# A change to a kernel

A Trainium2 kernel in raw Bass. Each change is traced through the code before it is run; then its result is given, and at the end why.

## The inputs

From the reference program:

~~~python
D_MODEL = 1024
BATCH = 1
SEQ = 256
DEPTH = 1
HEAD_DIM = 64
RMS_EPS = 1e-6
NEG_INF = -1e30
ATTN_SCALE = HEAD_DIM ** -0.5
POOL_WIDTH = 512
POOL_GROUPS = 4
POOL_GROUP_DIM = POOL_WIDTH // POOL_GROUPS
POOL_WINDOWS = (2, 4, 8, 16)
SWA_Q_HEADS = 8
SWA_KV_HEADS = 2
SWA_GROUP = SWA_Q_HEADS // SWA_KV_HEADS
SWA_WINDOW = 128
SWA_BLOCK = 128
SWA_WIDTH = SWA_Q_HEADS * HEAD_DIM
SWA_KV_WIDTH = SWA_KV_HEADS * HEAD_DIM
MOBA_HEADS = 8
MOBA_BLOCK = 256
MOBA_TOPK = 3
MOBA_Q_CHUNK = 64
MOBA_WIDTH = MOBA_HEADS * HEAD_DIM
N_BRANCH = 3
IN_SIZES = (POOL_WIDTH, POOL_WIDTH,
            SWA_WIDTH, SWA_KV_WIDTH, SWA_KV_WIDTH, SWA_WIDTH,
            MOBA_WIDTH, MOBA_WIDTH, MOBA_WIDTH, MOBA_WIDTH,
            N_BRANCH * D_MODEL)
IN_WIDTH = sum(IN_SIZES)
N_FOX_HEADS = 8
N_SB_HEADS = 8
FOX_WIDTH = N_FOX_HEADS * HEAD_DIM
SB_WIDTH = N_SB_HEADS * HEAD_DIM
N_GROUPS = 4
EXPERTS_PER_GROUP = 4
N_EXPERTS = N_GROUPS * EXPERTS_PER_GROUP
TOP_K_EXPERTS = 2
N_MOD = 6
def setup_inputs(seed=0):
    out = dict(first_inputs(seed))
    for name, value in second_inputs(seed + 1).items():
        if name != "x":
            out[name + "_2"] = value
    return out
def setup_inputs(seed=0):
    import zlib
    import numpy as np
    out = dict(_drawn_inputs(seed))
    spreads = {}
    factors = {'sink_logits': 8.0,
     'ada_b_2': 3.33,
     'norm1_g_2': 8.0,
     'b_forget_2': 8.0,
     'norm2_g_2': 5.529,
     'router_group_b_2': 8.0,
     'router_expert_b_2': 8.0,
     'final_g_2': 2.802}
    for name, (base, spread) in spreads.items():
        noise = np.random.default_rng([zlib.crc32(name.encode()), seed]).standard_normal(out[name].shape)
        drawn = base * np.exp(spread * noise) if base else spread * noise
        out[name] = jnp.asarray(drawn.astype(out[name].dtype))
    for name, factor in factors.items():
        out[name] = (out[name] * factor).astype(out[name].dtype)
    return out
~~~

## The kernel

This version passes the check below. Parts that the changes do not touch are left out, as marked.

~~~python
from contextlib import ExitStack
import numpy as np
import concourse.bass as bass
from concourse import mybir
F32 = mybir.dt.float32
F32R = mybir.dt.float32r
I32 = mybir.dt.int32
ALU = mybir.AluOpType
ACT = mybir.ActivationFunctionType
X = mybir.AxisListType.X
LN_EXP, SILU_SET = "natural_log_exp_and_others", "silu_and_others"
P = 128
T = 256
TT = T // P
D = 1024
KD = D // P
HD = 64
W512 = 512
# ... lines 19 to 25 left out
SLOTS = 64
# ... lines 27 to 31 left out
SPLIT = 4
POOL_FROM = 1
FIRST = ("cv",)
PIECES = (1, 0, 2, 3)
ADA_EARLY = 8
IN1 = dict(ax=0, az=512, bq=1024, bkv=1536, bz=1792, cq=2304, ck=2816, cv=3328, cz=3840, gate=4352)
IN2 = dict(qa=0, ka=512, va=1024, fa=1536, qb=1544, kb=2056, vb=2568, gate=3080)
VEC = {}
# ... lines 40 to 42 left out
    VEC[_name] = slice(_at, _at + _n)
    _at += _n
N_VEC = _at
CON = {}
# ... lines 47 to 69 left out
def plan():
    steps = []
    unit = lambda *u: steps.append(("unit",) + u)
    def unit_and_heads(u, n):
        if n == 2:
            steps.append(("begin",) + u)
            heads(todo)
        unit(*u)
# ... lines 78 to 87 stand in the diff
        if ada_due:
            unit("mod", ada_due.pop(0))
        if ada and not mod_only:
# ... lines 91 to 106 left out
    for name in ("cz", "bz", "az", "ax", "cq", "ck"):
        unit("fm", name, 0)
        unit("fm", name, 1)
        if name in ("ax", "ck"):
            some_ada()
# ... lines 112 to 119 stand in the diff
    for n, (u, entering) in enumerate(seq):
        unit_and_heads(u, entering)
# ... lines 122 to 131 stand in the diff
            some_ada()
    assert not todo
    steps += [("sigmoid", 16), ("y_split", "b"), ("fa_split",), ("y_split_low", "b")]
# ... lines 135 to 173 left out
            some_ada()
    some_ada(mod_only=True)
    unit("fa",)
# ... lines 177 to 184 stand in the diff
           (("proj", "f", 0, 1), 1), (("proj", "f", 1, 0), 0), (("proj", "f", 1, 1), 0)]
    for u, n in seq:
        unit_and_heads(u, n)
# ... lines 188 to 218 left out
    split = []
    for s in steps:
        split += [c for c in chunk_of(s) if c[0] != "ada" and c not in split]
    places, before = [], {}
# ... lines 223 to 231 left out
    for m, (place, first_use) in enumerate(places):
        if split[m] == FIRST:
            continue
        for i, q in enumerate(PIECES):
            at = min([place + i * (first_use - place) // (2 * SPLIT)] + [p for p, _ in places[m + 1:m + 2]])
# ... lines 237 to 240 left out
    steps = [x for i, s in enumerate(steps) for x in before.get(i, []) + [s]]
# ... lines 242 to 277 left out
def last_reader(chunk, first=False):
# ... lines 279 to 288 left out
    return slots, loads, uses, sorted((at, s) for s, at in enumerate(free))
SLOTS_OF_CHUNKS, LOADS_OF_SLOT, DENSE_LOADS, SLOTS_LEFT = place_chunks()
# ... lines 291 to 302 left out
def two_block_kernel(nc, a, out):
# ... lines 304 to 308 left out
    with ExitStack() as ctx:
        def sb(name, shape, dt=F32):
            return ctx.enter_context(nc.sbuf_tensor(name, shape, dt))
        def sem(name):
            return ctx.enter_context(nc.semaphore(name))
        rounded = {}
        def two_names(name, shape):
            at = -(-nc.sbuf_base // 32) * 32
            t = sb(name, shape)
# ... lines 318 to 332 stand in the diff
        probT = attn[:, 2:4, :]
        stat = sb("stat", [P, 10, 9])
        hstat = sb("hstat", [P, 2, 12])
        mod = sb("mod", [P, 2 * N_MOD, 4])
        aff = sb("aff", [P, 2, KD])
        c_wide = sb("c_wide", [P, KD, 32])
# ... lines 339 to 345 stand in the diff
        xn = gate_tm[:, 0]
# ... lines 347 to 352 stand in the diff
        fm4 = lambda at: work[:, at:at + 1024].rearrange("p (n t) -> p n t", n=4)
        y_high = dict(c=fm4(0), b=fm4(1024), a=fm4(2048), f=fm4(0), s=fm4(1024))
        y_low = {br: mixed[:, i] for br, i in dict(c=0, b=1, a=2, f=0, s=1).items()}
# ... lines 356 to 359 left out
        qm, km, vm, qs = fm4(0), fm4(1024), tm2(2048), fm4(3072)
        kb2, vb2 = gates[:, 16:20, :], gates[:, 20:24, :].rearrange("p k t -> p (k t)").rearrange("p (t n) -> p t n", t=TT)
        kvs = work[:, 4096:4608]
        soft = mixed[:, 2, 0:3, :].rearrange("p k t -> p (k t)").rearrange("p (b n) -> p b n", b=2)
# ... lines 364 to 376 left out
        unit_bank, o_bank, score_bank, trans_bank = bank[0:3], bank[3], bank[4:6], bank[6:8]
        out_bank = bank[0:4]
        gu_bank, x_bank = bank[4:6], bank[6:8]
        cs = lambda name: con[:, CON[name]]
        ident, ones = cs("ident"), cs("ones")
        x_loaded = [sem(f"x_loaded{t}") for t in range(TT)]
        ident_loaded = sem("ident_loaded")
        con_loaded = sem("con_loaded")
# ... lines 385 to 416 left out
        scores_done = sem("scores_done")
        scores_masked = sem("scores_masked")
        max_ready = sem("max_ready")
        exp_done = sem("exp_done")
        probs_ready = sem("probs_ready")
        pt_done = sem("pt_done")
        stick_ready = sem("stick_ready")
        pt_evicted = sem("pt_evicted")
        o_done = sem("o_done")
        o_evicted = sem("o_evicted")
# ... lines 427 to 432 stand in the diff
        sel_ready = sem("sel_ready")
        rounds_ready = sem("rounds_ready")
        dve_chain = sem("dve_chain")
# ... lines 436 to 460 left out
        def evicted(u):
            return (act_evicted if evictor(u) == "act" else dve_evicted), evict_count(u)
# ... lines 463 to 505 left out
        def _(sp):
# ... lines 507 to 516 left out
            first = slot(FIRST).rearrange("p (k n) -> p k n", n=W512)
            for q in pieces(FIRST):
                rows = slice(q * KD // SPLIT, (q + 1) * KD // SPLIT)
                sp.dma_start(first[:, rows, :], chunk_source(FIRST)[:, rows, :]).then_inc(first_loaded[q], 16)
            for n, c in enumerate(CHUNKS):
# ... lines 522 to 525 left out
                at, last_use = SLOTS_OF_CHUNKS[n]
# ... lines 527 to 604 left out
        def _(pe):
# ... lines 606 to 621 left out
            def unit(n, u, halves):
# ... lines 623 to 690 left out
                elif kind == "proj":
                    _, br, t, half = u
# ... lines 693 to 698 left out
                elif kind == "mT":
                    _, blk, t, half = u
                    pe.wait_ge(*evicted(("proj", "a" if blk == 1 else "s", t, half)))
# ... lines 702 to 704 left out
                elif kind == "wout":
                    _, blk, t, half = u
                    w = parts(("wout", blk, half), W512)
                    pe.wait_ge(*evicted(("mT", blk, t, 1)))
# ... lines 709 to 712 left out
                elif kind == "FT":
                    pe.wait_ge(fox_ready, 1)
# ... lines 715 to 717 left out
                elif kind == "logit":
                    t = u[1]
                    for k in range(KD):
                        if k % 4 == 0:
                            pe.wait_ge(*evicted(("hT", 2, t, k // 4)))
# ... lines 723 to 735 left out
            def operands(h):
                if h < 8:
# ... lines 738 to 800 stand in the diff
                                        skip_group_check=True)
            rank_bank = (len(UNITS) - 1) % 3
            EARLY_RESIDUALS = [i for i in range(4) if i != rank_bank][-2:]
            n, begun = 0, False
            for s in STEPS:
                if s == ("unit", "rank"):
                    pe.wait_ge(o_evicted, 16)
                    pe.wait_ge(act_evicted, evict_count([u for u in UNITS if evictor(u) == "act"][-1]))
                    pe.wait_ge(*evicted(("logit", 1)))
# ... lines 810 to 911 left out
        def _(act_e):
            links = [0]
            def link(ins):
                links[0] += 1
                ins.then_inc(act_chain, 1)
                act_e.wait_ge(act_chain, links[0])
# ... lines 918 to 1005 left out
            def probs(h):
                s = score[:, h % 2, :]
                if h < 24:
                    st = hstat[:, h % 2, :]
                    act_e.wait_ge(max_ready, h + 1)
                    if 8 <= h < 16:
                        nc.scalar.activation(st[:, 4:6], st[:, 0:2], ACT.Exp, bias=vec[:, VEC["sink"]][:, h - 8:h - 7])
                    nc.scalar.activation(s[:, 0:P], s[:, 0:P], ACT.Exp, bias=st[:, 0:1], accum_out=st[:, 2:3])
                    nc.scalar.activation(s[:, P:384], s[:, P:384], ACT.Exp, bias=st[:, 1:2], accum_out=st[:, 3:4])\
                      .then_inc(exp_done, 1)
                else:
                    z = soft[:, h % 2, :]
                    act_e.wait_ge(scores_masked, h + 1)
                    if h >= 26:
                        act_e.wait_ge(pt_done, h - 1)
                    else:
                        act_e.wait_ge(unit_done, UNITS.index(("proj", "a", 1, 1)) + 1)
                    link(nc.scalar.activation(z, s, ACT.Abs))
                    link(nc.scalar.activation(z, z, ACT.Exp, scale=-1.0))
                    nc.scalar.activation(z, z, ACT.Ln, bias=1.0).then_inc(exp_done, 1)
# ... lines 1026 to 1032 stand in the diff
                else:
                    act_e.wait_ge(stick_ready, h - 23)
                    nc.scalar.activation(probT[:, h % 2, :], score[:, h % 2, :], ACT.Exp).then_inc(pt_evicted, 1)
            def sigmoid(first_tile):
                block = 2 if first_tile < 16 and gates_made[0] >= 3 else 1
                units = [u for u in UNITS if u[0] == "tm" and u[1] in [f"{'gh'[block - 1]}{first_tile // 4 + i}" for i in range(2)]]
# ... lines 1039 to 1045 left out
            def split(c, q):
# ... lines 1047 to 1054 left out
                nc.scalar.activation(as_rounded(high(c)[:, piece]), src[:, piece], ACT.Copy).then_inc(chunk_hi, 1)
            def y_split(br):
                if br == "a":
                    act_e.wait_ge(*evicted(("mix", 1)))
                act_e.wait_ge(o_evicted, dict(a=4, c=4, b=8, f=12, s=16)[br])
                nc.scalar.activation(as_rounded(y_high[br]), y_low[br], ACT.Copy).then_inc(y_hi, 1)
            def load_final_g(i):
                if i == 0:
# ... lines 1063 to 1069 stand in the diff
                act_e.wait_ge(small_loaded, 16 * 3)
                nc.scalar.activation(as_rounded(fa_hi[:, :, :]), fa_w[:, :, :], ACT.Copy).then_inc(fa_hi_ready, 1)
            def logf():
# ... lines 1073 to 1075 left out
                nc.scalar.activation(fox[:, 1, :], fox[:, 2, :], ACT.Ln, bias=1.0).then_inc(fox_log, 1)
            n = 0
            for s in STEPS:
                if s[0] == "unit":
                    unit(n, s[1:])
                    n += 1
                elif s[0] == "norm":
# ... lines 1083 to 1092 stand in the diff
                    act_e.wait_ge(group_shifted, 1)
                    nc.scalar.activation(rt[:, 100:140], rt[:, 100:140], ACT.Exp).then_inc(group_exp, 1)
            def xg_half(it):
# ... lines 1096 to 1105 left out
            with act_e.Fori(0, rounds) as r:
                with act_e.Fori(0, PAIRS) as pair:
                    it = r * PAIRS + pair
                    for e in range(2):
                        act_e.wait_ge(gu_done, it * 2 + e + 1)
                        nc.scalar.activation(sil[HD:P, e, :], gu_bank[e][0:HD, :], ACT.Silu).then_inc(silu_done, 1)
# ... lines 1112 to 1116 left out
                    for half in range(2):
# ... lines 1118 to 1123 left out
                        nc.scalar.activation(as_rounded(y_high_pair[:, cols]), y_pair[:, cols], ACT.Copy).then_inc(y_high_ready, 1)
# ... lines 1125 to 1127 left out
        def _(pool_e):
            for s in STEPS:
                if s[0] == "split" and not low_on_dve(*s[1:]):
                    _, c, q = s
# ... lines 1132 to 1136 left out
        def _(dve):
            v = nc.vector
            links = [0]
            def link(ins):
                links[0] += 1
                ins.then_inc(dve_chain, 1)
                dve.wait_ge(dve_chain, links[0])
            dve.wait_ge(c_exp, 1)
            link(v.tensor_scalar(c_tmp[:, 1, :], c_tmp[:, 0, :], 1.0, None, ALU.add))
            link(v.reciprocal(c_tmp[:, 0, :], c_tmp[:, 1, :]))
# ... lines 1147 to 1153 stand in the diff
                dve.wait_ge(half_sumsq_ready, HALF_NORMS.index((n, t)) + 1)
                v.tensor_scalar(s[:, 8:9], s[:, 6:7], 1.0 / D, EPS, ALU.mult, ALU.add).then_inc(half_mean_ready, 1)
            def norm(n, t):
# ... lines 1157 to 1163 left out
                v.tensor_scalar(s[:, 1:2], s[:, 0:1], 1.0 / D, eps, ALU.mult, ALU.add).then_inc(ms_ready, 1)
# ... lines 1165 to 1178 left out
                else:
# ... lines 1180 to 1186 left out
                    v.tensor_scalar(xn[:, t, :], x_res[:, t, :], rstd, None, ALU.mult).then_inc(xn_ready, 1)
            def unit(n, u):
# ... lines 1189 to 1202 left out
                if kind == "hT" and u[1] == 0:
                    _, _, t, half = u
                    rows, cols = slice(4 * half, 4 * half + 4), slice(t * P, (t + 1) * P)
                    last = v.tensor_tensor(as_rounded(hT_lo[:, rows, cols]), b.rearrange("p (k t) -> p k t", k=4),
                                           was_rounded(hT[:, rows, cols]), ALU.subtract)
                elif kind == "hT":
                    _, norm_i, t, half = u
# ... lines 1210 to 1220 left out
                    if norm_i == 1:
                        link(last)
                        rows = slice(4 * half, 4 * half + 4), slice(t * P, (t + 1) * P)
                        last = v.tensor_tensor(as_rounded(hT_lo[:, rows[0], rows[1]]), hT_lo[:, rows[0], rows[1]],
                                               was_rounded(hT[:, rows[0], rows[1]]), ALU.subtract)
                elif kind == "mT":
                    _, blk, t, half = u
# ... lines 1228 to 1242 left out
                elif kind == "mod":
                    c = u[1]
                    if c // 2 in (2, 5):
                        dve.wait_ge(gate_rows_loaded, 16)
                        row = gate_rows[:, c // 2 == 5, (c % 2) * W512:(c % 2 + 1) * W512]
# ... lines 1248 to 1251 left out
                elif kind == "proj":
                    _, br, t, half = u
                    place = dict(c=2, b=1, a=0, f=0, s=1)
                    at = lambda br: gate_tm[:, place[br], t, half * W512:(half + 1) * W512]
# ... lines 1256 to 1261 left out
                elif kind == "wout":
                    _, blk, t, half = u
# ... lines 1264 to 1266 left out
                    else:
                        dve.wait_ge(dve_evicted, evict_count(u) - 1)
                        link(v.tensor_tensor(tmp, b[:, :], gate_rows[:, 0, half * W512:(half + 1) * W512], ALU.mult))
                        last = v.tensor_tensor(x, x, tmp, ALU.add)
                elif kind == "logit":
# ... lines 1272 to 1278 stand in the diff
                    pos = rt[:, 300:336].rearrange("p (t e) -> p t e", t=TT)
                    sel = rt[:, 0:32].rearrange("p (t e) -> p t e", t=TT)
                    link(v.scalar_tensor_tensor(pos[:, :, 0:16], b[:, 0:32].rearrange("p (t e) -> p t e", t=TT), 1.0,
# ... lines 1282 to 1286 left out
            def pool():
                dve.wait_ge(*evicted(("fm", "ax", 1)))
# ... lines 1289 to 1302 left out
            def split_low(c, q):
# ... lines 1304 to 1307 left out
            def y_split_low(br):
                dve.wait_ge(y_hi, Y_SPLITS.index(br) + 1)
                v.tensor_tensor(as_rounded(y_low[br]), y_low[br], was_rounded(y_high[br]), ALU.subtract).then_inc(y_split_done, 1)
            def fa_split():
                dve.wait_ge(fa_hi_ready, 1)
                v.tensor_tensor(as_rounded(fa_w[:, :, :]), fa_w[:, :, :], was_rounded(fa_hi[:, :, :]), ALU.subtract).then_inc(fa_split_done, 1)
            def mods(i):
                c = (2, 8)[i]
                dve.wait_ge(*evicted(("mod", c + 1)))
# ... lines 1317 to 1329 stand in the diff
                    else:
                        dve.wait_ge(pt_evicted, h - 1)
                mask = cs("mask_causal" if h < 8 or 16 <= h < 24 else "mask_swa" if h < 16 else "mask_strict")
                if 16 <= h < 24:
                    v.scalar_tensor_tensor(s[:, 0:P], b[:, 0:P], foxT[:, 0, h - 16:h - 15], mask[:, 0:P], ALU.add, ALU.add)
                    v.scalar_tensor_tensor(s[:, P:384], b[:, P:384], foxT[:, 1, h - 16:h - 15], mask[:, P:384], ALU.add, ALU.add)\
# ... lines 1336 to 1374 stand in the diff
            def logf():
                dve.wait_ge(fox_log, 1)
# ... lines 1377 to 1382 stand in the diff
                more = rt[:, scratch:scratch + 16 * n].rearrange("p (n i j) -> p n i j", n=n, i=4)
                same = rt[:, scratch + 16 * n:scratch + 32 * n].rearrange("p (n i j) -> p n i j", n=n, i=4)
                tie = cs("tie").rearrange("p (i j) -> p i j", i=4).unsqueeze(1).to_broadcast([P, n, 4, 4])
                v.tensor_tensor(more, other, own, ALU.is_gt)
                link(v.tensor_tensor(same, other, own, ALU.is_equal))
                link(v.tensor_tensor(same, same, tie, ALU.mult))
# ... lines 1389 to 1395 stand in the diff
            def route():
                dve.wait_ge(*evicted(("logit", 1)))
                fours = TT + TT * 4
# ... lines 1399 to 1413 left out
                v.tensor_tensor(sel, two, top.unsqueeze(2).to_broadcast([P, 8, 4]), ALU.mult).then_inc(sel_ready, 1)
# ... lines 1415 to 1430 left out
            def slots():
                dve.wait_ge(*evicted(("rank",)))
# ... lines 1433 to 1438 left out
                v.tensor_scalar(n_rounds[:, :], r[:, 3:4], 1.0, None, ALU.add).then_inc(rounds_ready, 1)
# ... lines 1440 to 1442 left out
            def columns(ap, pair):
                return ap[:, :, bass.ds(pair * 2, 2)].unsqueeze(3).to_broadcast([P, TT, 2, SLOTS])
            n = 0
            for s in STEPS:
# ... lines 1447 to 1454 stand in the diff
                for k in range(4, KD):
                    last = v.tensor_scalar(xg[:, k, :], x_bank[1][:, (k - 4) * P:(k - 3) * P], aff[:, 1, k:k + 1],
                                           mod[:, 7, k - 4:k - 3], ALU.mult, ALU.add)
# ... lines 1458 to 1460 left out
            def combined(it, pair, first=False):
# ... lines 1462 to 1464 left out
                v.tensor_tensor(combine, onehot, columns(comb, pair), ALU.mult).then_inc(combine_ready, 1)
            def slots_turned(it, odd):
                dve.wait_ge(combT_done, it + 1)
                turned = x_bank[0][:, 0:T]
                for e in range(2):
                    v.tensor_reduce(weight[HD:P, e:e + 1], turned[e * SLOTS:(e + 1) * SLOTS, :], X, ALU.add)
                v.tensor_scalar(as_rounded(slotT[odd]), turned, 0.0, None, ALU.not_equal).then_inc(slotT_ready, 1)
# ... lines 1472 to 1477 left out
            v.tensor_copy(as_rounded(y_high_pair), y_pair).then_inc(y_high_ready, 2)
            dve.wait_ge(y_high_ready, 2)
            v.tensor_tensor(as_rounded(y_pair), y_pair, was_rounded(y_high_pair), ALU.subtract).then_inc(y_ready, 2)
            def expert_pair(it, pair, odd):
                dve.wait_ge(gather_done, it * 2 + 2)
                dve.wait_ge(combine_ready, it + 1)
                v.tensor_tensor(onehot, iota, columns(pos, pair + 1), ALU.is_equal).then_inc(onehot_ready, 1)
                combined(it + 1, pair + 1)
                for e in range(2):
                    dve.wait_ge(silu_done, it * 2 + e + 1)
                    v.scalar_tensor_tensor(act[e * SLOTS:(e + 1) * SLOTS, :], sil[HD:P, e, :], weight[HD:P, e:e + 1],
                                           gu_bank[e][HD:P, :], ALU.mult, ALU.mult).then_inc(act_ready, 1)
# ... lines 1490 to 1492 left out
                for e in range(2):
                    dve.wait_ge(down_done, it * 2 + e + 1)
                    rows = slice(e * SLOTS, (e + 1) * SLOTS)
# ... lines 1496 to 1505 left out
            with dve.Fori(0, rounds) as r:
# ... lines 1507 to 1510 left out
                v.tensor_scalar(pos, pos, -float(SLOTS), None, ALU.add).then_inc(pos_moved, 1)
                dve.wait_ge(pos_moved, r + 1)
            for t in range(TT):
                norm(4, t)
def by_partition(w):
    return np.ascontiguousarray(w.reshape(-1, P, w.shape[1]).transpose(1, 0, 2).reshape(P, -1))
# ... lines 1517 to 1530 stand in the diff
    else:
        w, at = ((inp["w_in"], IN1["gate"]) if c[0][0] == "g" else (inp["w_in_2"], IN2["gate"]))
        at += W512 * int(c[0][1])
    return w[0][:, at:at + W512]
def kernel(**inputs):
    import concourse.bacc as bacc
    from concourse.bass_utils import run_bass_kernel_spmd
    inp = {k: np.asarray(v) for k, v in inputs.items()}
    columns = lambda v: v.reshape(-1, P).T
    rows = lambda v: np.broadcast_to(v.reshape(1, -1), (P, v.size))
    forget = np.zeros((P, 1), np.float32)
    forget[0:8, 0] = inp["b_forget_2"][0]
# ... lines 1543 to 1549 stand in the diff
    arrays["chunks"] = np.stack([by_partition(chunk_weights(inp, c)) for c in WIDE_CHUNKS])
    arrays["w_bkv"] = by_partition(chunk_weights(inp, ("bkv",)))
    for n in ("expert_w_gate_2", "expert_w_up_2", "expert_w_down_2"):
# ... lines 1553 to 1567 left out
~~~

## The check

Each version is built for the chip and then run in the instruction-level simulator with its race detector on. The run must end, and the outputs must be finite and agree with the reference within bounds. A version can fail by a data race, a semaphore race, a deadlock, NaN or inf, wrong values, a read of memory that it has not written, or a refusal by the build. The simulator fills memory that was never written with NaN and refuses most reads of bytes that still belong to an earlier tile.

## Change 1, to the kernel above

~~~diff
--- before.py
+++ after.py
@@ -78,10 +78,14 @@
         heads(todo, min(n, 1))
     def heads(todo, n=1):
         for _ in range(n):
-            h = todo.pop(0)
-            for kind, g in (("S", h), ("T", h - 1), ("V", h - 2)):
-                if first <= g < last:
-                    steps.append((kind, g))
+            steps.extend(todo.pop(0))
+    def pairs_of_heads(first):
+        turns = [[("S", first), ("P", first)], []]
+        for p in range(first, first + 8):
+            more = p + 1 < first + 8
+            turns.append([("S", p + 1)] * more + [("T", p)] + [("P", p + 1)] * more)
+            turns.append([("V", p)])
+        return turns
     ada = list(range(2 * N_MOD))
     ada_due = []
     def some_ada(mod_only=False):
@@ -112,8 +116,7 @@
         if name == "ax":
             steps.append(("pool",))
     steps.append(("load_final_g", 0))
-    first, last = 0, 16
-    todo = list(range(0, 18))
+    todo = pairs_of_heads(0)
     seq = [(("fm", "bq", 0), 1), (("fm", "bq", 1), 1), (("bkv",), 1), (("mix", 0), 0), (("mix", 1), 0)]
     seq += [(("tm", f"g{i}", t), 2 if (i, t) in ((2, 0), (3, 0), (0, 0)) else 1) for i in (4, 5, 2, 3, 0, 1) for t in range(TT)]
     low_due = None
@@ -122,10 +125,10 @@
         if low_due:
             steps.append(("y_split_low", low_due))
             low_due = None
-        if n == 10:
+        if n == 11:
             steps.append(("y_split", "c"))
             low_due = "c"
-        if n == 11:
+        if n == 12:
             steps.append(("y_split", "a"))
             low_due = "a"
         if u in (("bkv",), ("tm", "g5", 1), ("tm", "g3", 1)):
@@ -177,8 +180,7 @@
     steps.append(("logf",))
     unit("fm", "qb", 0)
     unit("FT",)
-    first, last = 16, 32
-    todo = list(range(16, 34))
+    todo = pairs_of_heads(8)
     seq = [(("fm", "qb", 1), 1), (("fm", "kb", 0), 1), (("fm", "kb", 1), 2), (("tm", "h0", 0), 1),
            (("tm", "h0", 1), 2), (("tm", "h1", 0), 1), (("tm", "h1", 1), 2), (("tm", "h2", 0), 1),
            (("tm", "h2", 1), 2), (("tm", "h3", 0), 1), (("tm", "h3", 1), 2), (("proj", "f", 0, 0), 1),
@@ -318,15 +320,15 @@
             rounded[name] = nc.alloc_sbuf_tensor_at(name + "_rounded", shape, F32R, offset=at)
             return t
         shared = dict(hT=[P, KD, T], work=[P, 6656], mixed=[P, 3, 4, T],
-                      gates=[P, 24, T], fa_w=[P, KD, 8], fa_hi=[P, KD, 8], x_res=[P, TT, D])
+                      gates=[P, 24, T], fa_w=[P, KD, 8], fa_hi=[P, KD, 8], x_res=[P, TT, D],
+                      sig=[P, 2, W512], fox_pick=[104, 8])
         ring = [two_names(f"ring{i}", [P, CHUNK]) for i in range(RING + 2)]
-        hT, work, mixed, gates, fa_w, fa_hi, x_res = (two_names(n, shape) for n, shape in shared.items())
+        hT, work, mixed, gates, fa_w, fa_hi, x_res, sig, fox_pick = (two_names(n, shape) for n, shape in shared.items())
         as_rounded = lambda ap: bass.AP(rounded[ap.tensor.name], ap.offset, ap.ap)
         was_rounded = lambda ap: as_rounded(ap).bitcast(F32)
         con = sb("con", [P, N_CON])
         vec = sb("vec", [P, N_VEC])
         gate_rows = sb("gate_rows", [P, 2, D])
-        sig = sb("sig", [P, 2, W512])
         ada_acc = sb("ada_acc", [P, W512])
         attn = sb("attn", [P, 4, 384])
         score = attn[:, 0:2, :]
@@ -339,7 +341,6 @@
         c_tmp = sb("c_tmp", [P, 2, KD])
         pw = sb("pw", [P, 4, P])
         rt_w = sb("rt_w", [P, KD, 20])
-        fox_neg_ident = sb("fox_neg_ident", [8, 8])
         foxT = sb("foxT", [P, TT, 8])
         n_rounds = sb("n_rounds", [P, 1], I32)
         gate_tm = gates[:, :, :].rearrange("p k t -> p (k t)").rearrange("p (b t f) -> p b t f", b=3, t=TT)
@@ -347,6 +348,7 @@
         fin_g = sig[:, :, :].rearrange("p h n -> p (h n)")
         norm_rows = fin_g
         fox = sig[0:8, :, :].rearrange("p h n -> p (h n)").rearrange("p (r t) -> p r t", r=4)
+        fox_split = sig[0:104, :, :].rearrange("p h n -> p (h n)")[:, 0:384]
         tmp = attn[:, :, :].rearrange("p b n -> p (b n)")[:, D:D + W512]
         junk = attn[:, :, :].rearrange("p b n -> p (b n)")[:, 0:D]
         hT_lo = work[:, 4608:6656].rearrange("p (k t) -> p k t", k=KD)
@@ -427,6 +429,7 @@
         fox_abs = sem("fox_abs")
         fox_log = sem("fox_log")
         fox_ready = sem("fox_ready")
+        fox_split_done = sem("fox_split_done")
         mods_ready = sem("mods_ready")
         group_shifted = sem("group_shifted")
         group_exp = sem("group_exp")
@@ -738,63 +741,72 @@
                     lo = HD * (h % 2)
                     return qm[lo:lo + HD, h // 2], km[lo:lo + HD, h // 2], [vm[:, t, h * HD:(h + 1) * HD] for t in range(TT)]
                 if h < 16:
-                    g = (h - 8) // 4
-                    lo = HD * g
-                    return (qs[lo:lo + HD, (h - 8) % 4], kvs[lo:lo + HD, 0:T],
-                            [kvs[:, T + t * P + g * HD:T + t * P + (g + 1) * HD] for t in range(TT)])
+                    lo = HD * (h % 2)
+                    return (qs[lo:lo + HD, (h - 8) // 2], kvs[lo:lo + HD, 0:T],
+                            [kvs[:, T + t * P + lo:T + t * P + lo + HD] for t in range(TT)])
                 i = h % 8
                 lo = HD * (i % 2)
                 q, k, v = (qm, km, vm) if h < 24 else (qs, kb2, vb2)
                 return q[lo:lo + HD, i // 2], k[lo:lo + HD, i // 2], [v[:, t, i * HD:(i + 1) * HD] for t in range(TT)]
-            def wait_operands(h):
-                if h in (0, 8, 16, 24):
+            def wait_operands(p):
+                if p % 4 == 0:
                     for u in ((("fm", "cq", 1), ("fm", "ck", 1)), (("fm", "bq", 1), ("bkv",)),
-                              (("fm", "qa", 1), ("fm", "ka", 1), ("FT",)), (("fm", "qb", 1), ("fm", "kb", 1)))[h // 8]:
+                              (("fm", "qa", 1), ("fm", "ka", 1), ("FT",)), (("fm", "qb", 1), ("fm", "kb", 1)))[p // 4]:
                         pe.wait_ge(*evicted(u))
-            def scores(h):
-                wait_operands(h)
-                if h >= 2:
-                    pe.wait_ge(scores_masked, h - 1)
-                b = score_bank[h % 2]
-                q, k, _ = operands(h)
-                if h < 24:
-                    fox_head = 16 <= h
+                if p == 8:
+                    pe.wait_ge(fox_split_done, 1)
+            def scores(p):
+                wait_operands(p)
+                if p:
+                    pe.wait_ge(scores_masked, 2 * p)
+                pair = [(score_bank[h % 2],) + operands(h)[0:2] for h in (2 * p, 2 * p + 1)]
+                if p < 12:
+                    fox_pair = 8 <= p
+                    if fox_pair:
+                        for h in (2 * p, 2 * p + 1):
+                            rows = slice(HD * (h % 2), HD * (h % 2) + 40)
+                            nc.tensor.matmul(score_bank[h % 2][:, 0:384],
+                                             as_rounded(fox_pick[rows, h - 16:h - 15]).to_broadcast([40, P]),
+                                             as_rounded(fox_split[rows]), start=True, stop=False, skip_group_check=True)
                     for t, (lo, n) in enumerate(((0, P), (P, T))):
-                        last = nc.tensor.matmul(b[:, lo:lo + n], q[:, t * P:(t + 1) * P], k[:, 0:n],
-                                                start=True, stop=not fox_head)
-                        if fox_head:
-                            row = fox_neg_ident[:, h - 16:h - 15].to_broadcast([8, P])
-                            last = nc.tensor.matmul(b[:, lo:lo + n], row, fox[:, 2, 0:n], start=False, stop=True)
+                        for b, q, k in pair:
+                            last = nc.tensor.matmul(b[:, lo:lo + n], q[:, t * P:(t + 1) * P], k[:, 0:n],
+                                                    start=not fox_pair, stop=True, skip_group_check=True)
                 else:
-                    nc.tensor.matmul(b[:, 0:T], k[:, 0:P], q[:, 0:T], start=True, stop=True)
-                    last = nc.tensor.matmul(b[:, T:T + P], k[:, P:T], q[:, P:T], start=True, stop=True)
+                    for b, q, k in pair:
+                        nc.tensor.matmul(b[:, 0:T], k[:, 0:P], q[:, 0:T], start=True, stop=True)
+                    for b, q, k in pair:
+                        last = nc.tensor.matmul(b[:, T:T + P], k[:, P:T], q[:, P:T], start=True, stop=True)
                 last.then_inc(scores_done, 1)
-            def turn(h):
-                b = trans_bank[h % 2]
-                if h >= 2:
-                    pe.wait_ge(pt_evicted, h - 1)
-                pe.wait_ge(probs_ready, h + 1)
-                if h < 24:
-                    for j in range(3):
-                        last = nc.tensor.transpose(b[:, j * P:(j + 1) * P], score[:, h % 2, j * P:(j + 1) * P], ident)
-                else:
-                    nc.tensor.matmul(b[:, 0:384], cs("suffix"), soft[:, h % 2, :], start=True, stop=False,
+            def turn(p):
+                for h in (2 * p, 2 * p + 1):
+                    b = trans_bank[h % 2]
+                    if p:
+                        pe.wait_ge(pt_evicted, h - 1)
+                    pe.wait_ge(probs_ready, h + 1)
+                    if p < 12:
+                        for j in range(3):
+                            last = nc.tensor.transpose(b[:, j * P:(j + 1) * P], score[:, h % 2, j * P:(j + 1) * P], ident)
+                    else:
+                        nc.tensor.matmul(b[:, 0:384], cs("suffix"), soft[:, h % 2, :], start=True, stop=False,
+                                         skip_group_check=True)
+                        last = nc.tensor.matmul(b[:, P:T], ones[:, 0:P], soft[:, h % 2, T:T + P], start=False, stop=True,
+                                                skip_group_check=True)
+                    last.then_inc(pt_done, 1)
+            def values(p):
+                if p % 4 == 0:
+                    pe.wait_ge(*evicted((("tm", "cv", 1), ("bkv",), ("tm", "va", 1), ("tm", "vb", 1))[p // 4]))
+                if p:
+                    pe.wait_ge(o_evicted, p)
+                pe.wait_ge(pt_evicted, 2 * p + 2)
+                pair = [(h % 2, o_bank[HD * (h % 2):HD * (h % 2) + HD, :], operands(h)[2]) for h in (2 * p, 2 * p + 1)]
+                for at, o, v in pair:
+                    nc.tensor.matmul(o[:, 0:T], v[0], probT[:, at, 0:T], start=True, stop=False,
                                      skip_group_check=True)
-                    last = nc.tensor.matmul(b[:, P:T], ones[:, 0:P], soft[:, h % 2, T:T + P], start=False, stop=True,
+                for at, o, v in pair:
+                    last = nc.tensor.matmul(o[:, P:T], v[1], probT[:, at, T:T + P], start=False, stop=True,
                                             skip_group_check=True)
-                last.then_inc(pt_done, 1)
-            def values(h):
-                if h in (0, 8, 16, 24):
-                    pe.wait_ge(*evicted((("tm", "cv", 1), ("bkv",), ("tm", "va", 1), ("tm", "vb", 1))[h // 8]))
-                if h % 2 == 0 and h >= 2:
-                    pe.wait_ge(o_evicted, h // 2)
-                pe.wait_ge(pt_evicted, h + 1)
-                _, _, v = operands(h)
-                o = o_bank[HD * (h % 2):HD * (h % 2) + HD, :]
-                nc.tensor.matmul(o[:, 0:T], v[0], probT[:, h % 2, 0:T], start=True, stop=False,
-                                 skip_group_check=True)
-                nc.tensor.matmul(o[:, P:T], v[1], probT[:, h % 2, T:T + P], start=False, stop=True,
-                                 skip_group_check=True).then_inc(o_done, 1)
+                last.then_inc(o_done, 1)
             def residual(n):
                 t, half = n // 2, n % 2
                 return nc.tensor.matmul(out_bank[n], ident, x_res[:, t, half * W512:(half + 1) * W512], start=True, stop=True,
@@ -1026,7 +1038,7 @@
             def turned(h):
                 act_e.wait_ge(pt_done, h + 1)
                 if h >= 2:
-                    act_e.wait_ge(o_done, h - 1)
+                    act_e.wait_ge(o_done, h // 2)
                 if h < 24:
                     nc.scalar.activation(probT[:, h % 2, :], trans_bank[h % 2][:, 0:384], ACT.Copy)\
                       .then_inc(pt_evicted, 1)
@@ -1063,7 +1075,7 @@
                     act_e.wait_ge(*evicted(SILU_UNITS[-1]))
                     act_e.dma_start(fin_g, a["fin1"]).then_inc(fin1_loaded, 16)
                 else:
-                    act_e.wait_ge(scores_done, 24)
+                    act_e.wait_ge(scores_done, 12)
                     act_e.wait_ge(scores_masked, 24)
                     act_e.dma_start(fin_g, a["fin2"]).then_inc(fin2_loaded, 16)
             def fa_split():
@@ -1083,10 +1095,12 @@
                     norm(s[1], s[2])
                 elif s[0] in ("norm_half", "sigmoid", "split", "y_split", "fa_split", "load_final_g"):
                     dict(norm_half=norm_half, load_final_g=load_final_g, sigmoid=sigmoid, split=split, y_split=y_split, fa_split=fa_split)[s[0]](*s[1:])
-                elif s[0] == "S":
-                    probs(s[1])
+                elif s[0] == "P":
+                    probs(2 * s[1])
+                    probs(2 * s[1] + 1)
                 elif s[0] == "T":
-                    turned(s[1])
+                    turned(2 * s[1])
+                    turned(2 * s[1] + 1)
                 elif s[0] == "logf":
                     logf()
                 elif s[0] == "route":
@@ -1147,7 +1161,7 @@
             link(v.memset(c_wide[:, :, :], 0.0))
             v.tensor_tensor(c_wide[:, :, 0], c_tmp[:, 0, :], vec[:, VEC["c"]], ALU.mult).then_inc(c_ready, 1)
             dve.wait_ge(ident_loaded, 16)
-            v.tensor_scalar(fox_neg_ident[:, :], ident[0:8, 0:8], -1.0, None, ALU.mult)
+            v.tensor_reduce(as_rounded(fox_pick[:, :]), ident[0:104, :].rearrange("p (b j) -> p j b", b=4)[:, 0:8, :], X, ALU.add, negate=True)
             norms_on_xn = [0]
             def norm_half(n, t):
                 s = stat[:, NORMS.index((n, t)), :]
@@ -1272,7 +1286,7 @@
                     t = u[1]
                     rb = vec[:, VEC["router_b"]]
                     if t == 0:
-                        dve.wait_ge(o_done, 32)
+                        dve.wait_ge(o_done, 16)
                     v.tensor_tensor(rt[:, 32 + 4 * t:36 + 4 * t], b[:, 0:4], rb[:, 0:4], ALU.add)
                     last = v.tensor_tensor(rt[:, 40 + 16 * t:56 + 16 * t], b[:, 4:20], rb[:, 4:20], ALU.add)
                 elif kind == "rank":
@@ -1317,13 +1331,9 @@
                 g = vec[:, VEC["norm1_g" if i == 0 else "norm2_g"]]
                 v.scalar_tensor_tensor(aff[:, i, :], mod[:, c:c + 2, :].rearrange("p c j -> p (c j)"), 1.0, g,
                                        ALU.add, ALU.mult).then_inc(mods_ready, 1)
-            def probs(h):
+            def masked(h):
                 s = score[:, h % 2, :]
-                st = hstat[:, h % 2, :]
                 b = score_bank[h % 2]
-                dve.wait_ge(scores_done, h + 1)
-                if h == 0:
-                    dve.wait_ge(con_loaded, 16)
                 if h >= 2:
                     if h - 2 < 24:
                         dve.wait_ge(pt_done, h - 1)
@@ -1336,39 +1346,49 @@
                      .then_inc(scores_masked, 1)
                 else:
                     v.tensor_tensor(s, b[:, 0:384], mask, ALU.add).then_inc(scores_masked, 1)
-                dve.wait_ge(scores_masked, h + 1)
-                if h < 24:
-                    ins = v.tensor_reduce(st[:, 0:1], s[:, 0:P], X, ALU.max, negate=True)
-                    ins = v.tensor_reduce(st[:, 1:2], s[:, P:384], X, ALU.max, negate=True)
-                    if 8 <= h < 16:
-                        link(ins)
-                        link(v.tensor_scalar(st[:, 8:9], vec[:, VEC["sink"]][:, h - 8:h - 7], -1.0, None, ALU.mult))
-                        ins = v.tensor_scalar(st[:, 0:2], st[:, 0:2], st[:, 8:9], None, ALU.min)
-                    ins.then_inc(max_ready, 1)
+            def probs(p):
+                dve.wait_ge(scores_done, p + 1)
+                if p == 0:
+                    dve.wait_ge(con_loaded, 16)
+                pair = (2 * p, 2 * p + 1)
+                for h in pair:
+                    masked(h)
+                for h in pair:
+                    s, st = score[:, h % 2, :], hstat[:, h % 2, :]
+                    dve.wait_ge(scores_masked, h + 1)
+                    if h < 24:
+                        ins = v.tensor_reduce(st[:, 0:1], s[:, 0:P], X, ALU.max, negate=True)
+                        ins = v.tensor_reduce(st[:, 1:2], s[:, P:384], X, ALU.max, negate=True)
+                        if 8 <= h < 16:
+                            link(ins)
+                            link(v.tensor_scalar(st[:, 8:9], vec[:, VEC["sink"]][:, h - 8:h - 7], -1.0, None, ALU.mult))
+                            ins = v.tensor_scalar(st[:, 0:2], st[:, 0:2], st[:, 8:9], None, ALU.min)
+                        ins.then_inc(max_ready, 1)
+                for h in pair:
+                    s, st = score[:, h % 2, :], hstat[:, h % 2, :]
                     dve.wait_ge(exp_done, h + 1)
-                    if 8 <= h < 16:
-                        link(v.tensor_tensor(st[:, 2:4], st[:, 2:4], st[:, 4:6], ALU.add))
-                    link(v.reciprocal(st[:, 6:8], st[:, 2:4]))
-                    v.tensor_scalar(s[:, 0:P], s[:, 0:P], st[:, 6:7], None, ALU.mult)
-                    v.tensor_scalar(s[:, P:384], s[:, P:384], st[:, 7:8], None, ALU.mult).then_inc(probs_ready, 1)
-                else:
-                    dve.wait_ge(exp_done, h + 1)
-                    z = soft[:, h % 2, :]
-                    v.scalar_tensor_tensor(z, s, 0.0, z, ALU.max, ALU.add).then_inc(probs_ready, 1)
-            def turned(h):
-                if h >= 24:
-                    dve.wait_ge(pt_done, h + 1)
-                    s = score[:, h % 2, :]
-                    v.tensor_tensor(s, s, trans_bank[h % 2][:, 0:384], ALU.subtract).then_inc(stick_ready, 1)
-            def outputs(h):
-                if h % 2 == 0:
-                    return
-                dve.wait_ge(o_done, h + 1)
-                mixer = (0, 1, 0, 1)[h // 8]
-                y = mixed[:, mixer, (h % 8) // 2, :]
-                if h < 16:
-                    if h in (1, 9):
-                        dve.wait_ge(*evicted(("fm", "cz" if h == 1 else "bz", 1)))
+                    if h < 24:
+                        if 8 <= h < 16:
+                            link(v.tensor_tensor(st[:, 2:4], st[:, 2:4], st[:, 4:6], ALU.add))
+                        link(v.reciprocal(st[:, 6:8], st[:, 2:4]))
+                        v.tensor_scalar(s[:, 0:P], s[:, 0:P], st[:, 6:7], None, ALU.mult)
+                        v.tensor_scalar(s[:, P:384], s[:, P:384], st[:, 7:8], None, ALU.mult).then_inc(probs_ready, 1)
+                    else:
+                        z = soft[:, h % 2, :]
+                        v.scalar_tensor_tensor(z, s, 0.0, z, ALU.max, ALU.add).then_inc(probs_ready, 1)
+            def turned(p):
+                for h in (2 * p, 2 * p + 1):
+                    if h >= 24:
+                        dve.wait_ge(pt_done, h + 1)
+                        s = score[:, h % 2, :]
+                        v.tensor_tensor(s, s, trans_bank[h % 2][:, 0:384], ALU.subtract).then_inc(stick_ready, 1)
+            def outputs(p):
+                dve.wait_ge(o_done, p + 1)
+                mixer = (0, 1, 0, 1)[p // 4]
+                y = mixed[:, mixer, p % 4, :]
+                if p < 8:
+                    if p in (0, 4):
+                        dve.wait_ge(*evicted(("fm", "cz" if p == 0 else "bz", 1)))
                     v.tensor_tensor(y, o_bank[:, 0:T], y, ALU.mult).then_inc(o_evicted, 1)
                 else:
                     v.tensor_copy(y, o_bank[:, 0:T]).then_inc(o_evicted, 1)
@@ -1377,6 +1397,16 @@
                 link(v.scalar_tensor_tensor(fox[:, 3, :], fox[:, 0, :], 0.0, fox[:, 1, :], ALU.min, ALU.subtract))
                 v.tensor_tensor_scan(fox[:, 2, :], ones[0:8, 0:1].to_broadcast([8, T]), fox[:, 3, :], 0.0, ALU.mult, ALU.add)\
                  .then_inc(fox_ready, 1)
+                zeros = cs("mask_causal")[0:104, P:T].unsqueeze(1).to_broadcast([104, 3, P])
+                link(v.tensor_copy(as_rounded(fox_split).rearrange("p (a b) -> p a b", a=3), zeros))
+                dve.wait_ge(fox_ready, 1)
+                high_at, low_at = fox_split[0:8], fox_split[32:40]
+                v.tensor_copy(as_rounded(high_at[:, 0:P]), fox[:, 2, 0:P])
+                link(v.tensor_copy(as_rounded(high_at[:, P:384]), fox[:, 2, :]))
+                v.tensor_tensor(as_rounded(low_at[:, 0:P]), fox[:, 2, 0:P], was_rounded(high_at[:, 0:P]), ALU.subtract)
+                link(v.tensor_tensor(as_rounded(low_at[:, P:384]), fox[:, 2, :], was_rounded(high_at[:, P:384]), ALU.subtract))
+                v.tensor_copy(as_rounded(fox_split[HD:HD + 8]), was_rounded(high_at))
+                v.tensor_copy(as_rounded(fox_split[HD + 32:HD + 40]), was_rounded(low_at)).then_inc(fox_split_done, 1)
             def ranks(dst, logits, n, scratch):
                 other = logits.unsqueeze(2).to_broadcast([P, n, 4, 4])
                 own = logits.unsqueeze(3).to_broadcast([P, n, 4, 4])
@@ -1389,7 +1419,7 @@
                 link(v.tensor_tensor(more, more, same, ALU.add))
                 link(v.tensor_reduce(dst, more, X, ALU.add))
             def zero():
-                dve.wait_ge(o_done, 32)
+                dve.wait_ge(o_done, 16)
                 v.memset(y_pair, 0.0).then_inc(gated_ready, 2)
                 link(v.memset(slotT[1], 0.0))
                 v.tensor_copy(as_rounded(slotT[1]), slotT[1]).then_inc(slotT_ready, 1)
@@ -1447,8 +1477,8 @@
                 if s[0] == "unit":
                     unit(n, s[1:])
                     n += 1
-                elif s[0] not in ("begin", "split", "y_split", "sigmoid", "load_final_g"):
-                    dict(norm_half=norm_half, split_low=split_low, y_split_low=y_split_low, fa_split=fa_split, norm=norm, S=probs, T=turned, V=outputs, pool=pool, mods=mods, logf=logf,
+                elif s[0] not in ("begin", "S", "split", "y_split", "sigmoid", "load_final_g"):
+                    dict(norm_half=norm_half, split_low=split_low, y_split_low=y_split_low, fa_split=fa_split, norm=norm, P=probs, T=turned, V=outputs, pool=pool, mods=mods, logf=logf,
                          zero=zero, route=route, slots=slots)[s[0]](*s[1:])
             def xg_half(it):
                 dve.wait_ge(gather_done, it * 2 + 2)
@@ -1517,14 +1547,16 @@
 def chunk_weights(inp, c):
     if c[0] == "ada":
         w, at = inp["ada_w_2"], c[1] * W512
+    elif c == ("proj", "b"):
+        return inp["w_proj_b"][0].reshape(2, 4, HD, D).transpose(1, 0, 2, 3).reshape(W512, D)
     elif c[0] == "proj":
-        return inp[dict(a="w_proj_a", b="w_proj_b", c="w_proj_c", f="w_branch_fox_2", s="w_branch_sb_2")[c[1]]][0]
+        return inp[dict(a="w_proj_a", c="w_proj_c", f="w_branch_fox_2", s="w_branch_sb_2")[c[1]]][0]
     elif c[0] == "wout":
         w, at = inp[("w_out", "w_out_2")[c[1] - 1]], c[2] * W512
     elif c[0] == "bkv":
         return inp["w_in"][0][:, IN1["bkv"]:IN1["bkv"] + 256]
-    elif c[0] == "bq":
-        w = inp["w_in"][0][:, IN1["bq"]:IN1["bq"] + W512]
+    elif c[0] in ("bq", "bz"):
+        w = inp["w_in"][0][:, IN1[c[0]]:IN1[c[0]] + W512]
         return w.reshape(D, 2, 4, HD).transpose(0, 2, 1, 3).reshape(D, W512)
     elif c[0] in IN1 or c[0] in IN2:
         w, at = (inp["w_in"], IN1[c[0]]) if c[0] in IN1 else (inp["w_in_2"], IN2[c[0]])
@@ -1543,7 +1575,7 @@
     router_b = np.concatenate([inp["router_group_b_2"][0], inp["router_expert_b_2"][0]])
     vec = np.concatenate([np.full((P, 1), EPS, np.float32), columns(inp["norm_g"]), columns(inp["norm1_g_2"]), columns(inp["norm2_g_2"]),
                           columns(inp["c_2"]), columns(inp["pool_scale"]), columns(inp["ada_b_2"]), forget,
-                          rows(inp["sink_logits"]), rows(router_b)], 1)
+                          rows(inp["sink_logits"].reshape(2, 4).T), rows(router_b)], 1)
     ada_b = inp["ada_b_2"].reshape(N_MOD, D)
     arrays = {n: np.ascontiguousarray(inp[n]) for n in ("x", "pool_w")}
     arrays["con"] = constants()
~~~

### Trace

1. Hunks in order.
- `plan`: turns become pair turns (`S`, `P`, `T`, `V`); the splits of `c` and `a` move from n 10 and 11 to 11 and 12; block 2 uses pairs 8 to 15.
- Memory: `sig` and new `fox_pick` [104, 8] get rounded names; `fox_neg_ident` goes; `fox_split` is `sig[0:104]`, columns 0:384; semaphore `fox_split_done` is new.
- PE: `operands` renumbers heads 8 to 15; `scores`, `turn`, `values` work by pair on banks 4 and 5, 6 and 7, and 3.
- ACT: `o_done` becomes `h // 2`; `scores_done` 24 becomes 12; dispatch gains `P`.
- DVE: `fox_pick` reduction, `o_done` 32 to 16, `masked`/`probs`/`turned`/`outputs` by pair, `fox_split` filled in `logf`.
- Host: permuted `bz`, `("proj", "b")` and sink logits.

2. Are there enough turns? The list starts with two entries and adds two per pair for 8 pairs: 18. Block 1 entering counts are 1,1,1,0,0, then 1,1,1,1,2,1,2,1,2,1,1,1: 18. Block 2 gives 1,1,2,1,2,1,2,1,2,1,2,1,1,0,0: 18. `V` of local pair j is turn 2j+3 counting from 0.

3. Does a moved split wait for something later in its own queue? `y_split("c")` needs `o_evicted` 4, from `V` 3, turn 9. The turns consumed after n=10 number 10 and after n=11 number 12, so `V` 3 precedes both splits. Old `V` 7 was also turn 9, and old `V` 23 and new `V` 11 share turn 9 in block 2, so the unseen place of `y_split("f")` meets the same need. High `c`, `b`, `a` overlay `qm`, `km`, `vm`; `o_evicted` 4 comes after every read of pairs 0 to 3.

4. Semaphore trips, PE. p=0: `S` has no mask wait; its last matmul makes `scores_done` 1. p=1: it waits `scores_masked` 2. p=15: 30. `turn` at p=1 waits `pt_evicted` 1 and 2 for heads 2 and 3, so each transposed bank's previous user is evicted; at p=15 it waits 29 and 30. `values` at p=15 waits `o_evicted` 15 and `pt_evicted` 32; `o_done` ends at 16, matching both changed waits in `zero` and `logit`.

5. ACT `turned`: head 2 waits `o_done` 1 and head 31 waits 15. The `probT` slot was last read by the preceding pair, so the count is exact. `V(p-1)` stands before `T(p)` in every queue, hence no circle here.

6. DVE pair p: both `masked` calls, both maxima, then both normalisations. `masked(26)` waits `pt_evicted` 25, head 24, from `T(12)` before `P(13)`. `masked(22)` waits `pt_done` 21. ACT runs head 2p, then 2p+1, on `max_ready` 2p+1 and 2p+2. DVE issues both maxima before waiting for `exp_done`, so neither side waits for a later item. For stick heads ACT needs `scores_masked` from DVE; `soft` reuse is held by `pt_done` h-1 from head 26 on.

7. Can `load_final_g` 1 block ACT? It needs `scores_done` 12 and `scores_masked` 24. Masking head 23 needs `pt_done` 22, thus ACT's `P(10)` at turn 4 and its `T(9)` in that turn. The old form needed ACT's head 21 at turn 5. The need has moved earlier; the exact place is left out. Waiting for pair 11's last score matmul also covers its `fox_split` reads, because matmuls complete in program order.

8. PSUM. The Trainium skill's TensorE and PSUM pages say different row tiles may overlap and must not write one bank together. Even heads start at row 0 and write bank 4; odd heads start at row 64 and write bank 5. The 40-row fox matmul starts at the same 0 or 64 as its head's 64-row matmul, so each bank sees one row tile. `values` uses full K, and output partitions 0 to 63 and 64 to 127 lie in different quadrants, so one `start=True` leaves the other head's bits alone.

9. Accumulation. The fox matmul sets bits on all 384 columns with `start=True`; both later score matmuls use `start=False` on 0:128 and 128:384 and add. For p below 8 both score matmuls use `start=True`; the second clears bits in columns 0:128 but not data, and nothing adds afterwards. Values do 0:T and then add on P:T.

10. `fox_pick`: `ident` as (b=4, j=32), transposed, first eight j, gives [104, 8, 4]. Row p, column j sums to 1 where p mod 32 = j, negated to -1. Rows 0:40 thus pick j and 32+j; rows 64:104 pick 64+j and 96+j. All 104×8 are written under the rounded name after `ident_loaded`. The add reduction writes F32R; it is four bytes wide and sums one nonzero value. Whether the builder treats it as low precision is not shown, and the Trainium skill does not say.

11. `fox_split`: are unused rows finite? A copy fills all 104×384 from `mask_causal[0:104, P:T]`. In the score layout those columns are queries 128 and up against keys 0 to 127, all allowed under a causal mask, so zero; the constant's construction is left out. DVE waited `con_loaded` at p=0. Rows 8:32 and 72:96 meet zero weights as well.

12. Overlap with `fox`. On partitions 0 to 7, `fox_split` takes columns 0:384, which is `fox` row 0 and half of row 1. Their last reader is the linked `scalar_tensor_tensor`; ACT's uses precede `fox_log`. The source `fox[:, 2]` is columns 512:768, untouched, so `FT` may read it meanwhile. Partitions 8 to 103 held `fin_g`; its norm readers feed the `fa` work that leads to `fox`, so they are earlier.

13. Sequence there: the zero fill is linked, `fox_ready` is waited, high copies are linked before low subtractions, and those are linked before the last copy from 32:40. Both inputs of each subtraction start at partition 0, so the VectorE quadrant warning does not apply. PE waits `fox_split_done` 1 at p=8 and all later pairs follow in its queue.

14. Values: high plus low times -1 restores the cumulative sum to close to fp32. The columns 0:P and P:384 match keys 0:128 and 0:256. `foxT` is added on DVE as before.

15. Renumbering: h = 8+2r+g. `qs` block r, half g holds original head 4g+r through the `bq` transpose (r, g). `kvs` uses half g. `mixed[:, 1, r]` has halves g; `bz` gets the same order, `w_proj_b.reshape(2, 4, HD, D).transpose(1, 0, 2, 3)` gives rows (r, g, d), and the sinks' `.T` puts sink[g, r] at 2r+g. All agree.

16. Space: `fox_neg_ident` leaves 32 bytes and `fox_pick` takes 32; `sig` merely moves. How PE dispatch and `chunk_of` treat the `P` step is left out.

17. Weighing: no fault was found. The riskiest new access is PE's read of `fox_split` over `sig`, closed by `pe.wait_ge(fox_split_done, 1)` and, against the DMA, by `act_e.wait_ge(scores_done, 12)`. The residual doubt is the F32R add reduction at build and unseen dispatch lines. The forecast is a pass.

Verdict before the run: it passes the check (chance of passing: 82 in 100).

### Result

The version was refused by the build.

~~~text
ValueError: Not accumulating in float32! This might be a precision bug. Fix or silence `with nc.allow_low_precision(reason=...):`
  line 1597, in kernel: two_block_kernel(nc, aps, out)
  line 1150, in two_block_kernel: @block.vector
  line 1164, in _: v.tensor_reduce(as_rounded(fox_pick[:, :]), ident[0:104, :].rearrange("p (b j) -> p j b", b=4)[:, 0:8, :], X, ALU.add, negate=True)
~~~

## Trying a fix

Step 10 raised this point and left it open. The message stops at line 1164, the new `fox_pick` reduction. Its operation is `ALU.add` and its output, `as_rounded(fox_pick[:, :])`, is F32R, so the build sees a sum over the four `b` entries that does not accumulate in float32. Change 1 set this off by replacing the F32 `tensor_scalar` into `fox_neg_ident`. This repair sums into F32 and still writes all 104 x 8 elements under the rounded name, which PE reads. Summing into `fox_pick` itself, then copying in place after a `link`, supplies both without more space; `zero` prepares `slotT[1]` the same way. No other printed reduction writes a rounded name.

~~~diff
--- before.py
+++ after.py
@@ -1162,5 +1162,6 @@
             v.tensor_tensor(c_wide[:, :, 0], c_tmp[:, 0, :], vec[:, VEC["c"]], ALU.mult).then_inc(c_ready, 1)
             dve.wait_ge(ident_loaded, 16)
-            v.tensor_reduce(as_rounded(fox_pick[:, :]), ident[0:104, :].rearrange("p (b j) -> p j b", b=4)[:, 0:8, :], X, ALU.add, negate=True)
+            link(v.tensor_reduce(fox_pick[:, :], ident[0:104, :].rearrange("p (b j) -> p j b", b=4)[:, 0:8, :], X, ALU.add, negate=True))
+            v.tensor_copy(as_rounded(fox_pick[:, :]), fox_pick[:, :])
             norms_on_xn = [0]
             def norm_half(n, t):
~~~

The add now accumulates into F32, and the rounding is a plain copy of values that are only -1 or zero, so nothing is lost. `link` raises `dve_chain` by one and its own counter follows. PE reads the copy only after `fox_split_done`, issued much later by DVE. Space is unchanged. The remaining risk is a fault that the build refusal hid, such as the F32R broadcast matmul or the unseen PE dispatch. Chance of passing: 82 in 100.

The patched version passed the check.

The run confirms that summing `fox_pick` in F32 and rounding it with a separate copy gets past the refusal, and that the rest of change 1 passes with it; the patched version was not run on a chip. The patch cures the fault and keeps all of the change. Its price is one more VectorE instruction and the wait of `link`, which the copy needs because it reads what the reduction wrote. The printed code shows no other place to mend.

## Why change 1 failed

The deciding rule comes from the message and the patch together. The message says only that the add reduction does not accumulate in float32; the same reduction builds once its output is `F32`, so the builder judges it by its output dtype, and `allow_low_precision` is the only exception that it names. The `F32R` dtype comes from `two_names`, on whose second tensor `as_rounded` rebuilds the access pattern. Harmless values do not enter into it. Before the change these lines were safe because `fox_neg_ident` was an `F32` tile from `sb`, written elementwise, with no accumulation to judge.

On a chip. The build refuses this version, so no program exists and nothing reaches a chip.

The trace in hindsight. Step 10 states true facts but stops short. It set down that "The add reduction writes F32R", then reasoned that it is "four bytes wide and sums one nonzero value" and left the legality open. The width and the harmless values were weighed although a dtype check need not look at either. Step 17 went wrong: it repeated the doubt, found no fault and forecast a pass, although the version carried the refused reduction.

The print offered enough for a stronger doubt: `two_names` with `F32R`, `as_rounded` on the output, `ALU.add` in a `tensor_reduce`, and a refusal by the build named among the ways to fail, though not the float32 rule itself. The printed passing code offers a contrast: its `v.tensor_reduce` calls with `ALU.add` write `weight` and `dst`, neither through `as_rounded`, while its printed rounded outputs come from elementwise or copy instructions.

The recounts of turns in step 2, of semaphore values in step 4 and of the 32 bytes in step 16 hold. The patched version passed, so the check showed no second fault behind the refusal.

To carry over. When a change sends a `tensor_reduce` with `ALU.add` through `as_rounded`, check the output's dtype by itself: an `F32R` output is refused without `allow_low_precision`, even where the sum is exact. Reduce into an `F32` tile and round in a separate elementwise or copy instruction, with a wait between the two.
